# A change to a kernel

A Trainium2 kernel in raw Bass. Each change is traced through the code before it is run; then its result is given, and at the end why.

## The inputs

From the reference program:

~~~python
D_MODEL = 2048
BATCH = 1
SEQ = 256
DEPTH = 1
HEAD_DIM = 64
SCALE = HEAD_DIM ** -0.5
Q_BLOCK = 128
NORM_EPS = 1e-6
NEG = -1e30
TINY = 1e-30
DIL_GROUPS = ((128, 1), (512, 4), (2048, 16))
N_DIL_GROUPS = 3
A_HEADS = 8
A_WIDTH = A_HEADS * HEAD_DIM
B_HEADS = 16
B_KV_GROUPS = 2
B_HEADS_PER_GROUP = B_HEADS // B_KV_GROUPS
CMP_LEN = 32
CMP_STRIDE = 16
CMP_HIDDEN = 256
SEL_LEN = 64
SEL_TOPK = 16
SEL_LOCAL = 2
FORCED_SCORE = 1e6
WIN = 512
B_WIDTH = B_HEADS * HEAD_DIM
C_HEADS = 8
C_VDIM = 2 * HEAD_DIM
C_WIDTH = C_HEADS * C_VDIM
N_BUCKETS = 32
BIAS_MAX_DIST = 2048
N_BIAS_A = N_DIL_GROUPS * A_HEADS
N_BIAS_HEADS = N_BIAS_A + B_HEADS + C_HEADS
D_FF = 4 * D_MODEL
N_BRANCHES = 3
IN_SPLITS = (
    3 * N_DIL_GROUPS * A_HEADS * HEAD_DIM,
    B_HEADS * HEAD_DIM,
    6 * B_KV_GROUPS * HEAD_DIM,
    3 * B_HEADS,
    C_HEADS * 2 * HEAD_DIM,
    C_HEADS * 2 * HEAD_DIM,
    C_HEADS * C_VDIM,
    N_BRANCHES * D_MODEL,
)
IN_COLS = sum(IN_SPLITS)
def setup_inputs(seed: int = 0) -> dict:
    key = jax.random.key(seed)
    ks = jax.random.split(key, 24)
    f32 = jnp.float32
    L = DEPTH
    def w(k, shape, fan_in):
        return jax.random.normal(k, shape, f32) * fan_in ** -0.5
    def gain(k, shape):
        return 1.0 + 0.02 * jax.random.normal(k, shape, f32)
    return {
        "x": jax.random.normal(ks[0], (BATCH, SEQ, D_MODEL), f32),
        "rel_bias": 0.2 * jax.random.normal(ks[1], (N_BUCKETS, N_BIAS_HEADS), f32),
        "w_in": w(ks[2], (L, D_MODEL, IN_COLS), D_MODEL),
        "cmp_k_pos": 0.2 * jax.random.normal(ks[3], (L, CMP_LEN, HEAD_DIM), f32),
        "cmp_v_pos": 0.2 * jax.random.normal(ks[4], (L, CMP_LEN, HEAD_DIM), f32),
        "cmp_k_w1": w(ks[5], (L, CMP_LEN * HEAD_DIM, CMP_HIDDEN), CMP_LEN * HEAD_DIM),
        "cmp_k_w2": w(ks[6], (L, CMP_HIDDEN, HEAD_DIM), CMP_HIDDEN),
        "cmp_v_w1": w(ks[7], (L, CMP_LEN * HEAD_DIM, CMP_HIDDEN), CMP_LEN * HEAD_DIM),
        "cmp_v_w2": w(ks[8], (L, CMP_HIDDEN, HEAD_DIM), CMP_HIDDEN),
        "diff_lambda": 0.1 * jax.random.normal(ks[9], (L, 4, HEAD_DIM), f32),
        "diff_norm": gain(ks[10], (L, C_VDIM)),
        "w_branch_a": w(ks[11], (L, A_WIDTH, D_MODEL), A_WIDTH),
        "w_branch_b": w(ks[12], (L, B_WIDTH, D_MODEL), B_WIDTH),
        "w_branch_c": w(ks[13], (L, C_WIDTH, D_MODEL), C_WIDTH),
        "w_out": w(ks[14], (L, D_MODEL, D_MODEL), D_MODEL),
        "norm_mix_pre": gain(ks[15], (L, D_MODEL)),
        "norm_mix_post": gain(ks[16], (L, D_MODEL)),
        "norm_mlp_pre": gain(ks[17], (L, D_MODEL)),
        "norm_mlp_post": gain(ks[18], (L, D_MODEL)),
        "w_up": w(ks[19], (L, D_MODEL, D_FF), D_MODEL),
        "w_down": w(ks[20], (L, D_FF, D_MODEL), D_FF),
    }
def setup_inputs(seed=0):
    import zlib
    import numpy as np
    out = dict(_drawn_inputs(seed))
    spreads = {}
    factors = {'cmp_k_pos': 78.403,
     'diff_lambda': 3.712,
     'diff_norm': 3.6,
     'norm_mix_post': 10.626,
     'norm_mlp_pre': 36.152,
     'norm_mlp_post': 60.346,
     'cmp_v_pos': 2.842}
    for name, (base, spread) in spreads.items():
        noise = np.random.default_rng([zlib.crc32(name.encode()), seed]).standard_normal(out[name].shape)
        drawn = base * np.exp(spread * noise) if base else spread * noise
        out[name] = jnp.asarray(drawn.astype(out[name].dtype))
    for name, factor in factors.items():
        out[name] = (out[name] * factor).astype(out[name].dtype)
    return out
~~~

## The kernel

This version passes the check below. Parts that the changes do not touch are left out, as marked.

~~~python
import math
from collections import namedtuple
from contextlib import ExitStack
import concourse.bass as bass
from concourse import mybir
from concourse.alu_op_type import AluOpType as ALU
F32 = mybir.dt.float32
F32R = mybir.dt.float32r
ACT = mybir.ActivationFunctionType
AX = mybir.AxisListType.X
P = 128
D = 2048
SEQ = 256
HD = 64
DFF = 8192
KC = D // P
W = 512
UR = 2
RING = 4
# ... lines 20 to 22 left out
TINY = 1e-30
NEG = -1e30
LAM_INIT = 0.8 - 0.6
NCMP = 15
CSTRIDE = 16
A_Q, A_K, A_V = 0, 1536, 3072
B_Q, B_KV = 4608, 5632
C_Q, C_K, C_V = 6448, 7472, 8496
M_G = 9520
B_LAST = 304
CH = KC // UR
ORDER = [("qk_a", 6, CH), ("v_a", 3, CH), ("q_b", 2, CH), ("kv_b", 2, CH), ("qk_c", 4, CH), ("v_c", 2, CH),
         ("gate", 12, CH), ("branch", 4, 10), ("out", 4, CH),
         ("up0", 8, CH), ("down0", 4, 16), ("up1", 8, CH), ("down1", 4, 16)]
U0, C0 = {}, {}
_u = _c0 = 0
for _n, _c, _k in ORDER:
    U0[_n], C0[_n] = _u, _c0
    _u += _c * _k
# ... lines 42 to 49 stand in the diff
for _n, _c, _k in ORDER:
    V0[_n], S0[_n], T0[_n] = _v, _s, _t
    _v += _c * V_OF.get(_n, 1)
    _s += _c * S_OF.get(_n, 1)
    _t += _c * T_OF.get(_n, 1)
STORE_AT = 3
Pair = namedtuple("Pair", "kind s t o q_tile k_tile row row_step out first last")
def attention_pairs():
    pairs = []
    for k in range(4):
        for g in range(3):
            pairs.append(Pair("a", 9 * k + g, 9 * k + 9 + g, 9 * k + 10 + g, 4 * g + k, 4 * g + k, 8 * g + 2 * k, 1,
                              k, g == 0, g == 2))
    for q in range(16):
        h, br = q // 2, q % 2
        pairs.append(Pair("b", 38 + 3 * q, 41 + 3 * q, 44 + 3 * q, h, h // 4 + 2 * br, 24 + 2 * h, 1,
                          4 + h, br == 0, br == 1))
    for h in range(8):
        pairs.append(Pair("c", 89 + 5 * h, 94 + 5 * h, 99 + 5 * h, h, h, 40 + h, 0, 12 + h, True, True))
# ... lines 69 to 89 left out
def stage_steps(n):
    return 6 + sum(slot < n for slot in STAGE_T)
def pairs_transposed(n):
    return sum(pr.t < n for pr in PAIRS)
FIRST = "first"
MID_ORDER = [(0, 0), (0, 1), (1, 0), (1, 1), (0, 2), (1, 2), (0, 3), (1, 3)]
MID_READY = {tb: n + 1 for n, tb in enumerate(MID_ORDER)}
class Pos:
    def __init__(self, k, per=0, i=0):
        self.k, self.per, self.i = k, per, i
    def __add__(self, n):
        return Pos(self.k + n, self.per, self.i)
    def count(self, n=0):
        if isinstance(self.i, int):
            return self.k + n + self.per * self.i
        return self.i * self.per + (self.k + n)
    def loads(self):
        r = 16 * (self.k // RING + 1)
        if isinstance(self.i, int):
            return r + 16 * (self.per // RING) * self.i
        return self.i * (16 * (self.per // RING)) + r
def wait(eng, sem, value):
    if not (isinstance(value, int) and value <= 0):
        eng.wait_ge(sem, value)
def trunk(nc, x, rel_bias, w_in, cmp_k_pos, cmp_v_pos, cmp_k_w1, cmp_k_w2, cmp_v_w1, cmp_v_w2, diff_lambda,
# ... lines 115 to 121 left out
    def sem(name):
        if name not in sems:
            sems[name] = ctx.enter_context(nc.semaphore(name))
        return sems[name]
# ... lines 126 to 170 left out
    w_hi = put("ring", "w_hi", [P, RING, UR, W], F32R)
    w_lo = put("ring", "w_lo", [P, RING, UR, W], F32R)
# ... lines 173 to 189 left out
    u_hi = put("u", "u_hi", [P, 32, SEQ], F32R, at=0)
    u_lo = put("u", "u_lo", [P, 32, SEQ], F32R, at=32768)
# ... lines 192 to 227 left out
    ps = ctx.enter_context(nc.psum_tensor("ps", [P, 8, 512], F32))
# ... lines 229 to 240 left out
    def value(p, s, d):
# ... lines 242 to 253 left out
    def _(sp):
        def load(u, slot, view, kc, col, cols=W):
            wait(sp, sem("lo_ready"), u.count(1 - RING))
            sp.dma_start(raw[:, slot, :, 0:cols], view[:, kc:kc + UR, bass.ds(col, cols)]).then_inc(
                sem(f"raw_loaded{slot}"), 16)
        def chunk(u, view, kc, n, col, cols=W, s0=0):
# ... lines 260 to 288 left out
        def store_gates(c):
            sp.wait_ge(sem("evac_s"), Pos(S0["gate"] + 2, 2, c).count())
# ... lines 291 to 298 left out
        def load_gates(n, b):
            sp.wait_ge(sem("gates_stored"), 16 * (4 * b + n + 1))
            wait(sp, sem("merge_done"), n - 1)
# ... lines 302 to 326 left out
        def down(h, i):
# ... lines 328 to 340 left out
    def _(pool):
# ... lines 342 to 354 left out
        for p, pr in enumerate(PAIRS):
            for d in range(2):
                m = 2 * p + d
                wait(pool, sem("logits_ready"), m - 3)
# ... lines 359 to 374 left out
        pool.dma_start(gain_row[:, :], bass.AP(norm_mix_post.tensor, 0, [[0, P], [1, D]])).then_inc(sem("gain_loaded"), 16)
# ... lines 376 to 378 left out
        pool.wait_ge(sem("evac_v"), V0["up0"])
        pool.dma_start(gain_row[:, :], bass.AP(norm_mlp_post.tensor, 0, [[0, P], [1, D]])).then_inc(sem("gain_loaded"), 16)
    @block.tensor
    def _(pe):
        def unit(u, slot, hi, lo, kc, pair, cols=W, first=False, last=False, free=None):
            pe.wait_ge(sem("lo_ready"), u.count(1))
            for t in range(2):
                if free is not None:
                    for name, value in free[t]:
                        wait(pe, sem(name), value)
                acc = ps[:, 2 * pair + t, 0:cols]
                for k in range(UR):
                    tok = slice(t * P, (t + 1) * P)
                    a, b = first and k == 0, last and k == UR - 1
                    pe.matmul(acc, hi[:, kc + k, tok], w_hi[:, slot, k, 0:cols], start=a, stop=False)
                    pe.matmul(acc, hi[:, kc + k, tok], w_lo[:, slot, k, 0:cols], start=False, stop=False)
                    mm = pe.matmul(acc, lo[:, kc + k, tok], w_hi[:, slot, k, 0:cols], start=False, stop=b)
                if last and t == 0:
                    mm.then_inc(sem("half_done"), 1)
            mm.then_inc(sem("unit_used"), 1)
        def chunk(u, n, hi, lo, kc, pair, cols=W, s0=0, between=(), free=None, before_last=None, ends=True):
            for j in range(n):
                if before_last and j == n - 2:
                    before_last()
                unit(u + j, (s0 + j) % RING, hi, lo, kc + UR * j, pair, cols, j == 0, ends and j == n - 1,
                     free if j == 0 else None)
# ... lines 405 to 410 stand in the diff
            tok = slice(t * P, (t + 1) * P)
            for j in range(first, n):
                if before and j in before:
                    before[j]()
                pe.wait_ge(sem("lo_ready"), (u + j).count(1))
                slot, c = (u + j).k % RING, kc + UR * j
                for k in range(UR):
                    a, b = j == 0 and k == 0, j == n - 1 and k == UR - 1
                    pe.matmul(ps[:, t, :], hi[:, c + k, tok], w_hi[:, slot, k, :], start=a, stop=False)
                    pe.matmul(ps[:, t, :], hi[:, c + k, tok], w_lo[:, slot, k, :], start=False, stop=False)
                    mm = pe.matmul(ps[:, t, :], lo[:, c + k, tok], w_hi[:, slot, k, :], start=False, stop=b)
                if t == 0 and j == n - 1:
                    mm.then_inc(sem("half_done"), 1)
                if t == 1:
                    mm.then_inc(sem("unit_used"), 1)
        def transposed(t, source, ready):
            for name, value in ready:
                wait(pe, sem(name), value)
            wait(pe, sem("tevac_v"), t.count())
            wait(pe, sem("tevac_s"), t.count())
# ... lines 431 to 435 left out
        def first_chunk(k, u, src, ready, free, also=None):
            def pair(g):
                ready(g)
                wait(pe, sem(f"h_lo{k}"), 2 * (g - 3))
                for c in range(2):
                    for t in range(2):
                        kc = 2 * g + c
                        tr = pe.transpose(ps[:, 2 + g % 4, 256 * c + P * t:256 * c + P * t + P],
                                          src[:, t, kc * P:(kc + 1) * P], ident[:, :])
# ... lines 445 to 449 left out
            for j in range(CH):
                pe.wait_ge(sem(f"h_lo{k}"), 2 * j + 2)
                unit(u + j, j % RING, h_hi, h_lo, UR * j, 0, W, j == 0, j == CH - 1, free if j == 0 else None)
# ... lines 453 to 469 left out
        def tiles_out(t, slot, name, n, per=0, i=0):
            e, es = Pos(V0[name] + n, per, i), Pos(S0[name] + n, per, i)
            return lambda: transposed(t, stage_tiles(slot), [("evac_v", e.count()), ("evac_s", es.count())])
        def qk(name, i, between):
            chunk(Pos(U0[name], 2 * CH, i), CH, h_hi, h_lo, 0, 0, between=between, free=pair_free(name, -1, i))
            chunk(Pos(U0[name] + CH, 2 * CH, i), CH, h_hi, h_lo, 0, 1, free=pair_free(name, 0, i),
                  between=[tiles_out(Pos(T0[name], 2, i), 0, name, 1, 2, i)])
        def values(name, i, between=()):
# ... lines 478 to 492 left out
        def slot_half(n, t):
            c, s = divmod(n, CH)
            cols = B_LAST if c == 3 else W
            pe.wait_ge(sem("lo_ready"), XS + n + 1)
            if s == 0:
                if c == 0:
                    pe.wait_ge(sem(("evac_v", "evac_s")[t]), (V0, S0)[t]["q_b"])
                elif t:
                    name, value = taken(c - 1, 0)
                    pe.wait_ge(sem(name), value)
# ... lines 503 to 505 left out
                else:
                    name, value = taken(c - 2, 1)
                    pe.wait_ge(sem(name), value)
            acc, tok, slot = ps[:, slot_bank(c, t), 0:cols], slice(t * P, (t + 1) * P), n % RING
            for k in range(UR):
                kc = UR * s + k
                pe.matmul(acc, h_hi[:, kc, tok], w_hi[:, slot, k, 0:cols], start=kc == 0, stop=False)
                pe.matmul(acc, h_hi[:, kc, tok], w_lo[:, slot, k, 0:cols], start=False, stop=False)
                mm = pe.matmul(acc, h_lo[:, kc, tok], w_hi[:, slot, k, 0:cols], start=False, stop=kc == KC - 1)
            if t:
                mm.then_inc(sem("unit_used"), 1)
            elif s == CH - 1:
                mm.then_inc(sem("half_done"), 1)
        def late_tiles(n):
            t = STAGE_T[n]
            if t in STAGE_CHUNK:
                c = STAGE_CHUNK[t]
                pe.wait_ge(sem("evac_v"), V0["q_b"] + c + 1)
                pe.wait_ge(sem("evac_s"), S0["q_b"] + c + 1)
# ... lines 525 to 529 left out
            wait(pe, sem("pt_copied0"), min(before, NAB))
            wait(pe, sem("pt_copied1"), before)
# ... lines 532 to 538 left out
        def scores(p):
# ... lines 540 to 542 left out
            for d in range(2):
                wait(pe, sem("logits_ready"), 2 * p + d - 1)
# ... lines 545 to 552 left out
        def transposes(p):
# ... lines 554 to 559 left out
            for d in range(2) if pr.kind != "c" else (1,):
                wait(pe, sem(f"pt_copied{d}"), p)
# ... lines 562 to 565 left out
        def outputs(p):
# ... lines 567 to 569 left out
            if pr.first:
                wait(pe, sem("o_taken"), pr.out)
            if pr.kind == "c":
# ... lines 573 to 575 left out
                mm = pe.matmul(ps[:, bank, P:2 * P], pt[:, 2 * P:3 * P], value(p, 1, 0), start=False, stop=True)
            else:
# ... lines 578 to 580 left out
                for s in range(2):
                    for d in range(2):
                        pt = p_t[:, 2 * (p % 2) + d, :]
                        mm = pe.matmul(ps[64 * d:64 * d + 64, bank, P * s:2 * P], value(p, s, d),
                                       pt[:, 0:2 * P] if s == 0 else pt[:, 2 * P:3 * P],
                                       start=pr.first and s == 0, stop=pr.last and s == 1)
            mm.then_inc(sem("pv_done"), 1)
        def compress_first(v):
# ... lines 589 to 593 left out
            for c in range(KC):
                strip = slice(32 * (c % 4), 32 * (c % 4) + 32)
                mm = pe.matmul(ps[strip, 2 + v, 0:256], blocks_t[:, v, c, :], (w1k, w1v)[v][:, c, :],
                               start=c < 4, stop=c >= KC - 4)
            mm.then_inc(sem("hidden_rows"), 1)
# ... lines 599 to 605 left out
        def compress2():
# ... lines 607 to 611 left out
            for g in range(2):
                for hc in range(2):
                    mm = pe.matmul(ps[:, 3, 64 + 64 * g:128 + 64 * g],
                                   hid_v[:, hc, g, :, :].rearrange("p a n -> p (a n)"), w2v[:, hc, :],
                                   start=hc == 0, stop=hc == 1)
            mm.then_inc(sem("compressed_mm"), 1)
        def cmp_scores():
            pe.wait_ge(sem("compressed"), 1)
            pe.wait_ge(sem("o_split_lo"), 6)
            for t in range(2):
                for h in range(8):
                    mm = pe.matmul(ps[:, 4 + t, 2 * NCMP * h:2 * NCMP * (h + 1)], q_b[:, h, t * P:(t + 1) * P],
                                   kc_diag[:, h // 4, :, :].rearrange("p a n -> p (a n)"), start=True, stop=True)
            mm.then_inc(sem("cmp_scores"), 1)
# ... lines 626 to 633 left out
        def cmp_outputs():
            pe.wait_ge(sem("cmp_pt_copied"), 1)
            for h in range(8):
                q, e = h // 2, h % 2
                mm = pe.matmul(ps[:, 2 + h // 2, 256 * (h % 2):256 * (h % 2) + 256],
                               vc_diag[:, q // 2, 2 * e:2 * e + 2, :].rearrange("p a n -> p (a n)"),
                               cmp_pt[:, 2 * q:2 * q + 2, :].rearrange("p a n -> p (a n)"), start=True, stop=True)
            mm.then_inc(sem("cmp_pv"), 1)
        def output_transposes(j):
# ... lines 643 to 645 left out
            wait(pe, sem("o_split_lo"), j + 1 if j >= 2 else 0)
# ... lines 647 to 655 left out
        for n in range(NSLOT):
# ... lines 657 to 660 left out
            elif s not in (1, CH - 1):
# ... lines 662 to 668 left out
                outputs(O_SLOT[n])
            if n in S_SLOT:
                scores(S_SLOT[n])
            for f in pe_steps.get(n - B0, ()):
                f()
        pe.wait_ge(sem("o_split_lo"), 10)
        pe.wait_ge(sem("evac_s"), S0["branch"])
        for n in range(4):
            for b in range(3):
                before = sum(BR_UNITS[:b])
                t = Pos(T0["branch"] + n - 1)
                between = [] if (n == 0 or b != 1) else [
                    lambda t=t, n=n: transposed(t, lambda q, h: br_stage[:, (n - 1) % 2, h, q * P:(q + 1) * P],
                                                [("merge_done", n)])]
                chunk(Pos(U0["branch"] + 10 * n + before), BR_UNITS[b], o_hi, o_lo, BR_KC[b], b,
                      s0=(10 * n + before) % RING, between=between,
                      free=[[("evac_v", V0["branch"] + 2 * (3 * n + b - 3) + 1 + h if n else 0)] for h in range(2)])
        def plain(name, i, n, hi, lo, between=(), before_last=None):
            if name.startswith("down") and isinstance(i, int):
# ... lines 688 to 697 stand in the diff
            before_last=lambda: pe.wait_ge(sem("tevac_v"), T0["out"]))
        with pe.Fori(1, 3) as i:
            plain("out", i, CH, h_hi, h_lo)
        def mid_pair(n):
            halves, g = ([n // 4], n % 4) if n < 8 else ([0, 1], n - 4)
            for t in halves:
                pe.wait_ge(sem("mid_ready"), MID_READY[t, g // 2])
            wait(pe, sem("h_lo2"), 2 * (n - 3))
            for c in range(2):
                for t in halves:
                    kc = 2 * g + c
                    tr = pe.transpose(ps[:, 2 + g % 4, 256 * c + P * t:256 * c + P * t + P],
                                      mid[:, t, kc * P:(kc + 1) * P], ident[:, :])
            tr.then_inc(sem("h_t2"), 1)
        u3 = Pos(U0["out"] + 3 * CH)
        chunk(u3, 4, h_hi, h_lo, 0, 0, free=[[("evac_v", V0["out"] + 5 + t)] for t in range(2)], ends=False)
        half_pass(u3, CH, h_hi, h_lo, 0, 0, 4)
        half_pass(u3, CH, h_hi, h_lo, 0, 1, 4, {7: lambda: [mid_pair(0), mid_pair(1)]})
        def up_first():
            u = Pos(U0["up0"])
            for t in range(2):
                for j in range(4):
                    pe.wait_ge(sem("h_lo2"), 2 * (4 * t + j) + 2)
                    pe.wait_ge(sem("lo_ready"), (u + j).count(1))
                    if j == 0:
                        pe.wait_ge(sem("evac_v"), V0["up0"] - 1 + t)
                        pe.wait_ge(sem("evac_s"), S0["up0"] - 1 + t)
                    for k in range(UR):
                        kc, tok = UR * j + k, slice(t * P, (t + 1) * P)
                        pe.matmul(ps[:, t, :], h_hi[:, kc, tok], w_hi[:, j, k, :], start=kc == 0, stop=False)
                        pe.matmul(ps[:, t, :], h_hi[:, kc, tok], w_lo[:, j, k, :], start=False, stop=False)
                        mm = pe.matmul(ps[:, t, :], h_lo[:, kc, tok], w_hi[:, j, k, :], start=False, stop=False)
                    if t == 1:
                        mm.then_inc(sem("unit_used"), 1)
                    for n in ({0: [2], 1: [3], 2: [4, 5]}, {0: [6], 1: [7], 2: [8], 3: [9]})[t].get(j, ()):
                        mid_pair(n)
            for j in range(4, CH):
                pe.wait_ge(sem("h_lo2"), 2 * (j + 4) + 2)
                unit(u + j, j % RING, h_hi, h_lo, UR * j, 0, W, False, j == CH - 1)
                if j + 2 < CH:
                    mid_pair(j + 6)
        def up_tiles(name, c, i):
            e = Pos(V0[name] + c + 1, 2, i)
            return lambda: transposed(Pos(T0[name] + c, 2, i), lambda q, h: up_stage[:, c % 2, h, q * P:(q + 1) * P],
                                      [("evac_v", e.count())])
        def up(name, i, between):
            for c in range(2):
# ... lines 745 to 751 stand in the diff
                chunk(Pos(U0[name] + CH * c, 2 * CH, i), CH, h_hi, h_lo, 0, c, free=free,
                      between=between if c == 0 else [up_tiles(name, 0, i)])
        for h in range(2):
            up(f"up{h}", 0, ())
            with pe.Fori(1, 4) as i:
                up(f"up{h}", i, [up_tiles(f"up{h}", -1, i)])
            plain(f"down{h}", 0, 16, u_hi, u_lo, [up_tiles(f"up{h}", -1, 4)],
                  before_last=lambda h=h: pe.wait_ge(sem("tevac_v"), T0[f"down{h}"]))
            with pe.Fori(1, 4 - h) as i:
                plain(f"down{h}", i, 16, u_hi, u_lo)
        u3 = Pos(U0["down1"] + 48)
        chunk(u3, 12, u_hi, u_lo, 0, 0, free=[[("evac_v", V0["down1"] + 5 + t)] for t in range(2)], ends=False)
        half_pass(u3, 16, u_hi, u_lo, 0, 0, 12)
        half_pass(u3, 16, u_hi, u_lo, 0, 1, 12)
        pe.wait_ge(sem("unit_used"), UNITS)
    @block.scalar
    def _(act):
        def split(u, slot):
            if isinstance(u.count(), int) and u.count() >= UNITS:
                return
            act.wait_ge(sem(f"raw_loaded{slot}"), u.loads())
            wait(act, sem("unit_used"), u.count(1 - RING))
            act.activation(w_hi[:, slot, :, :], raw[:, slot, :, :], ACT.Copy).then_inc(sem("hi_ready"), 1)
        def chunk(u, n, s0=0, after=None, early=None):
            for j in range(n):
                if early and j == n - 1:
                    early()
                split(u + (j + LEAD), (s0 + j + LEAD) % RING)
                for f in (after or {}).get(j, ()):
                    f()
        def copy_out(dst, pair, e, scale=None):
            u_done, count = e
            act.wait_ge(sem("unit_used"), u_done)
            act.activation(dst, ps[:, 2 * pair + 1, 0:dst.shape[-1]], ACT.Copy,
                           scale=1.0 if scale is None else scale).then_inc(sem("evac_s"), 1)
        def t_out(t, dst):
            act.wait_ge(sem("transposed"), t.count(1))
            act.activation(dst, ps[:, T_BANK + 1, :].rearrange("p (a n) -> p a n", a=2), ACT.Copy).then_inc(
                sem("tevac_s"), 1)
        def t_split(t, dst, scale=1.0):
            act.wait_ge(sem("transposed"), t.count(1))
            act.activation(dst, ps[:, T_BANK:T_BANK + 2, :].rearrange("p b (a n) -> p (b a) n", a=2), ACT.Copy,
# ... lines 794 to 799 left out
        def first_chunk(k, u, src, ready):
            def pair(g):
                act.wait_ge(sem(f"h_t{k}"), g + 1)
                for c in range(2):
                    kc = 2 * g + c
                    act.activation(h_hi[:, kc, :], ps[:, 2 + g % 4, 256 * c:256 * c + 256], ACT.Copy,
                                   scale=columns[:, 8 * k + kc:8 * k + kc + 1]).then_inc(sem(f"h_hi{k}"), 1)
# ... lines 807 to 814 left out
            for j in range(CH):
# ... lines 816 to 820 left out
                wait(act, sem(f"squared{k}"), j)
                square(k, t, slice(b, b + 1), src[:, t, W * b:W * b + W]).then_inc(sem(f"squared{k}"), 1)
# ... lines 823 to 842 left out
        def values(name, i, dst, after=None):
# ... lines 844 to 854 left out
        def evacuate(c):
            act.wait_ge(sem("unit_used"), XS + CH * (c + 1))
            scale = rstd_q[:, 1:2] if c in (0, 1, 4, 6) else rstd_s
            cols = B_LAST if c == 3 else W
            if c >= 8:
                act.wait_ge(sem("pv_done"), NA)
            dst = v_c[:, 1, W * (c - 8):W * (c - 7)] if c >= 8 else stage[:, c % 2, 1, 0:cols]
            act.activation(dst, ps[:, slot_bank(c, 1), 0:cols], ACT.Copy, scale=scale).then_inc(sem("evac_s"), 1)
# ... lines 863 to 868 left out
        def gate_tanh(c, h):
            if h == 0:
                act.wait_ge(sem("half_done"), C0["gate"] + c + 1)
                wait(act, sem("gates_stored"), 16 * c)
            else:
                act.wait_ge(sem("unit_used"), U0["gate"] + CH * (c + 1))
            act.activation(stage[:, 0, h, :], ps[:, slot_bank(c + 10, h), :], ACT.Tanh, scale=rstd_half[:, h:h + 1]).then_inc(
                sem("evac_s"), 1)
        def pt_copy(p):
            act.wait_ge(sem("pt_ready1"), p + 1)
            wait(act, sem("pv_done"), p - 1)
            act.activation(p_t[:, 2 * (p % 2) + 1, :], ps[:, 5, 0:384], ACT.Copy).then_inc(sem("pt_copied1"), 1)
        def exps(p):
# ... lines 882 to 884 left out
            for d in range(2):
                m = 2 * p + d
                act.wait_ge(sem("logits_ready"), m + 1)
                for t in range(2):
# ... lines 889 to 893 left out
                    part = logits[:, m % 8, row_part(t)]
                    e = act.activation(part, part, ACT.Exp, bias=top, scale=-1.0, accum_out=total)
                e.then_inc(sem("exps_done"), 1)
        def scale(p):
# ... lines 898 to 901 left out
            for t in range(2):
                part = logits[:, (2 * p + d) % 8, row_part(t)]
# ... lines 904 to 906 left out
        def take(p):
# ... lines 908 to 910 left out
            if pr.kind == "a":
                act.wait_ge(sem("table_stored"), 16)
                act.activation(o_at[:, pr.out, :], src, ACT.Copy).then_inc(sem("o_taken"), 1)
            elif pr.kind == "b":
                act.activation(o_bt[:, pr.out - 4, :], src, ACT.Copy).then_inc(sem("o_taken"), 1)
# ... lines 916 to 937 left out
        def o_split(q):
            if q < 2:
                act.wait_ge(sem("hidden_rows"), 2)
                act.activation(o_hi[:, 2 * q:2 * q + 2, :], o_at[:, 2 * q:2 * q + 2, :], ACT.Copy).then_inc(
                    sem("o_split_hi"), 1)
            elif q < 6:
# ... lines 944 to 946 left out
                act.activation(o_hi[:, 8 + 2 * q:10 + 2 * q, :], ps[:, C_BANKS[q % 2], :].rearrange("p (a n) -> p a n", a=2),
                               ACT.Copy, scale=c_gain[:, 0:1]).then_inc(sem("o_split_hi"), 1)
            else:
                act.wait_ge(sem("b_ready"), q - 5)
                act.activation(o_hi[:, 2 * q - 8:2 * q - 6, :], o_bt[:, 2 * q - 12:2 * q - 10, :], ACT.Copy).then_inc(
# ... lines 952 to 979 left out
        def product_squares(name, k, i):
            for t in range(2):
                if k == 1:
                    if t == 0:
                        act.wait_ge(sem("half_done"), Pos(C0[name], 1, i).count(1))
                    else:
                        act.wait_ge(sem("unit_used"), Pos(U0[name], CH, i).count(CH))
                    src = ps[:, t, :]
                else:
                    act.wait_ge(sem("evac_v"), Pos(V0[name] + t + 1, 2, i).count())
                    src = y[:, t, bass.ds(i * W, W)]
                act.wait_ge(sem("evac_s"), Pos(S0[name] + t, 2, i).count())
                square(k, t, bass.ds(i, 1), src).then_inc(sem("evac_s"), 1)
# ... lines 993 to 1000 left out
        def out_squares(t):
            if t == 0:
                act.wait_ge(sem("half_done"), C0["out"] + 4)
            else:
                act.wait_ge(sem("unit_used"), U0["up0"])
            act.wait_ge(sem("evac_s"), S0["up0"] - 2 + t)
            square(1, t, slice(3, 4), ps[:, t, :]).then_inc(sem("evac_s"), 1)
# ... lines 1008 to 1010 left out
        def mid_pair(n):
            halves, g = (slice(P * (n // 4), P * (n // 4) + P), n % 4) if n < 8 else (slice(0, SEQ), n - 4)
            act.wait_ge(sem("h_t2"), n + 1)
            for c in range(2):
                kc = 2 * g + c
                act.activation(h_hi[:, kc, halves], ps[:, 2 + g % 4, 256 * c + halves.start:256 * c + halves.stop],
                               ACT.Copy, scale=columns[:, 16 + kc:17 + kc]).then_inc(sem("h_hi2"), 1)
        def mid_square(n):
            t, b = MID_ORDER[n]
            act.wait_ge(sem("mid_ready"), n + 1)
            wait(act, sem("squared2"), n)
            square(2, t, slice(b, b + 1), mid[:, t, W * b:W * b + W]).then_inc(sem("squared2"), 1)
        u3, u4 = Pos(U0["out"] + 3 * CH), Pos(U0["up0"])
        for j in range(5):
            split(u3 + (j + LEAD), (j + LEAD) % RING)
# ... lines 1026 to 1041 left out
        for j in range(4, CH + LEAD):
            split(u4 + j, j % RING)
            if j + 2 < 12:
                mid_pair(j + 2)
            if j - 2 < 8:
                mid_square(j - 2)
        root_step(2)
        act.wait_ge(sem("rstd_steps2"), 7)
        def up(name, i, h):
            u, t = Pos(U0[name], 2 * CH, i), Pos(T0[name], 2, i)
            def relu(c):
                act.wait_ge(sem("half_done"), Pos(C0[name] + c + 1, 2, i).count())
                act.activation(up_stage[:, c, 0, :], ps[:, 2 * c, :], ACT.Relu, scale=rstd[:, 2, 0:1]).then_inc(sem("evac_s"), 1)
                act.wait_ge(sem("unit_used"), (u + CH * (c + 1)).count())
                act.activation(up_stage[:, c, 1, :], ps[:, 2 * c + 1, :], ACT.Relu, scale=rstd[:, 2, 1:2]).then_inc(sem("evac_s"), 1)
            if not (name == "up0" and isinstance(i, int)):
                chunk(u, CH, after={2: [lambda: t_split(t + (-1), u_hi[:, bass.ds(i * 8 - 4, 4), :])]}
                      if not isinstance(i, int) else None)
            relu(0)
            chunk(u + CH, CH, after={2: [lambda: t_split(t, u_hi[:, bass.ds(i * 8, 4), :])]})
            relu(1)
        def down(h, i):
# ... lines 1064 to 1073 stand in the diff
            with act.Fori(1, 4) as i:
                up(f"up{h}", i, h)
            down(h, 0)
            with act.Fori(1, 4 - h) as i:
                down(h, i)
        u3 = Pos(U0["down1"] + 48)
        for j in range(13):
            split(u3 + (j + LEAD), (j + LEAD) % RING)
        for t in range(2):
            act.wait_ge(sem("evac_v"), V0["down1"] + 7 + t)
            act.wait_ge(sem("evac_s"), S0["down1"] + 6 + t)
            square(3, t, slice(3, 4), y[:, t, 3 * W:4 * W]).then_inc(sem("evac_s"), 1)
            act.wait_ge(sem("rstd_steps3"), 7 * t + 2)
            act.activation(root[:, 3, t:t + 1], mean[:, 3, t:t + 1], ACT.Sqrt).then_inc(sem("root3"), 1)
    @block.vector
    def _(dve):
        def split(u, slot):
            if isinstance(u.count(), int) and u.count() >= UNITS:
                return
            dve.wait_ge(sem("hi_ready"), u.count(1))
            wait(dve, sem("unit_used"), u.count(1 - RING))
            dve.tensor_tensor(w_lo[:, slot, :, :], raw[:, slot, :, :], w_hi[:, slot, :, :].bitcast(F32),
                              ALU.subtract).then_inc(sem("lo_ready"), 1)
        def chunk(u, n, s0=0, after=None, early=None):
            for j in range(n):
                if early and j == n - 1:
                    early()
                split(u + (j + LEAD), (s0 + j + LEAD) % RING)
                for f in (after or {}).get(j, ()):
                    f()
        def copy_out(dst, pair, half_done, scale=None):
            dve.wait_ge(sem("half_done"), half_done)
            src = ps[:, 2 * pair, 0:dst.shape[-1]]
            if scale is None:
                dve.tensor_copy(dst, src).then_inc(sem("evac_v"), 1)
            else:
                dve.tensor_scalar(dst, src, scale, None, ALU.mult).then_inc(sem("evac_v"), 1)
# ... lines 1111 to 1128 left out
        def rstd_first(k, name, value):
            dve.wait_ge(sem(name), value)
# ... lines 1131 to 1142 left out
        def first_chunk(k, u, also):
            def pair(g):
                dve.wait_ge(sem(f"h_hi{k}"), 2 * g + 2)
                for c in range(2):
                    kc = 2 * g + c
# ... lines 1148 to 1168 left out
        def make_table():
            dve.wait_ge(sem("table_mm"), 1)
            dve.tensor_tensor(table[:, :], ps[0:48, 6, :], dmask[:, :], ALU.add).then_inc(sem("table_ready"), 1)
# ... lines 1172 to 1174 left out
        for n in range(2):
            dve.tensor_tensor_reduce(lam_prod[:, n, :], lam_rows[:, 2 * n, :], lam_rows[:, 2 * n + 1, :], 1.0, 0.0,
                                     ALU.mult, ALU.add, lam2[:, n:n + 1]).then_inc(sem("lam_steps"), 1)
# ... lines 1178 to 1189 left out
        def values(name, i, dst, after=None):
# ... lines 1191 to 1194 left out
        dve.scalar_tensor_tensor(neg_lam[:, :], lam2[:, 3:4], -LAM_INIT, lam2[:, 2:3], ALU.add, ALU.subtract).then_inc(
# ... lines 1196 to 1201 left out
        def evacuate(c):
            dve.wait_ge(sem("half_done"), C0["q_b"] + c + 1)
            scale = rstd_q[:, 0:1] if c in (0, 1, 4, 6) else rstd_v
            cols = B_LAST if c == 3 else W
            if c >= 8:
                dve.wait_ge(sem("pv_done"), NA)
            dst = v_c[:, 0, W * (c - 8):W * (c - 7)] if c >= 8 else stage[:, c % 2, 0, 0:cols]
            dve.tensor_scalar(dst, ps[:, slot_bank(c, 0), 0:cols], scale, None, ALU.mult).then_inc(sem("evac_v"), 1)
# ... lines 1210 to 1215 left out
        def double(slot, cols, first):
            for h in range(2):
                for a in range(2):
                    last = dve.tensor_copy(dup[:, h, first:first + cols // HD, a, :],
# ... lines 1220 to 1223 left out
        def double_first():
            dve.wait_ge(sem("evac_v"), V0["kv_b"] + 1)
            dve.wait_ge(sem("evac_s"), S0["kv_b"] + 1)
# ... lines 1227 to 1229 left out
        def double_second():
            dve.wait_ge(sem("evac_v"), V0["kv_b"] + 2)
            dve.wait_ge(sem("evac_s"), S0["kv_b"] + 2)
            double(1, 128, 6).then_inc(sem("dup_ready"), 1)
            dve.tensor_copy(v_b[:, :, 1, :], stage[:, 1, :, 128:256]).then_inc(sem("v_b_copied"), 1)
            for h in range(2):
                last = dve.tensor_copy(head_gates[:, h, :, :], stage[:, 1, h, 256:304].rearrange("p (h b) -> p b h", b=3))
            last.then_inc(sem("bgate_steps"), 1)
# ... lines 1238 to 1242 left out
        def block_part(n):
# ... lines 1244 to 1250 left out
            dve.tensor_tensor(blocks_t[half, v, :, NCMP * g:NCMP * g + NCMP], src,
                              pos.to_broadcast([64, KC, NCMP]), ALU.add).then_inc(sem("blocks_ready"), 1)
        def add_bias(p):
            pr = PAIRS[p]
            dve.wait_ge(sem("table_ready"), 1)
            wait(dve, sem("pt_ready1"), p - 3)
            for d in range(2):
# ... lines 1258 to 1260 left out
                for t in range(2):
# ... lines 1262 to 1265 left out
                    rows = bias[:, m % 4, P - 1::-1] if t == 0 else bias[:, m % 4, ::-1]
# ... lines 1267 to 1292 left out
        def scale(p):
            pr = PAIRS[p]
            dve.wait_ge(sem("exps_done"), 2 * p + 1)
            for t in range(2):
                part = logits[:, 2 * p % 8, row_part(t)]
                by = a_tot[:, p // 3 % 2, 2 * t:2 * t + 1] if pr.kind == "a" else coef[:, p % 2, t, 0:1]
                last = dve.tensor_scalar(part, part, by, None, ALU.mult)
            last.then_inc(sem("probs_ready0"), 1)
        def difference(p):
            dve.wait_ge(sem("probs_ready1"), p + 1)
            for t in range(2):
                first, second = logits[:, 2 * p % 8, row_part(t)], logits[:, (2 * p + 1) % 8, row_part(t)]
                last = dve.scalar_tensor_tensor(first, second, coef[:, p % 2, t, 1:2], first, ALU.mult, ALU.add)
            last.then_inc(sem("probs_ready0"), 1)
        def pt_copy(p):
            dve.wait_ge(sem("pt_ready0"), p + 1)
            wait(dve, sem("pv_done"), p - 1)
# ... lines 1310 to 1339 left out
        def gelu_second():
            dve.wait_ge(sem("gelu_tanh"), 1)
            h, e = hid[:, 0, :], hid[:, 2, :]
            dve.scalar_tensor_tensor(hid_k[:, :, :].rearrange("p a n -> p (a n)"), e[:, 0:60], 1.0, h[:, 0:60],
                                     ALU.add, ALU.mult).then_inc(sem("gelu_ready"), 1)
# ... lines 1345 to 1351 left out
        def compressed():
            dve.wait_ge(sem("compressed_mm"), 1)
            for q in range(4):
                part = slice(32 * q, 32 * q + 32)
                dve.tensor_scalar(vc_diag[part, :, q, :], ps[part, 3, 64:192].rearrange("p (g n) -> p g n", g=2), 0.5,
                                  None, ALU.mult)
            for a in range(2):
                part = slice(64 * a, 64 * a + 64)
                last = dve.tensor_scalar(kc_diag[part, :, a, :], ps[part, 3, 0:30].rearrange("p (g n) -> p g n", g=2),
                                         0.5, None, ALU.mult)
            last.then_inc(sem("compressed"), 1)
        def cmp_first():
            dve.wait_ge(sem("cmp_scores"), 1)
            for t in range(2):
                last = dve.tensor_tensor(
                    cmp_l[:, t, :, :], ps[:, 4 + t, 0:16 * NCMP].rearrange("p (h n) -> p h n", h=16),
                    bmask[:, t, :].rearrange("p (a n) -> p a n", a=1).to_broadcast([P, 16, NCMP]), ALU.add)
            last.then_inc(sem("cmp_steps"), 1)
# ... lines 1370 to 1394 left out
        def cmp_fourth(js):
            dve.wait_ge(sem("cmp_pv"), 1)
            for j in js:
                o = o_bt[:, 2 * j:2 * j + 2, :].rearrange("p a n -> p (a n)")
                dve.tensor_tensor(o, ps[:, 2 + j, :], o, ALU.add).then_inc(sem("b_ready"), 1)
# ... lines 1400 to 1448 left out
        def merge(n, b):
            dve.wait_ge(sem(f"gates_loaded{n % 2}_{b}"), 16 * (n // 2 + 1))
            dst = br_stage[:, n % 2, :, :] if b == 0 else br_tmp[:, :, :]
            for h in range(2):
                if h == 0:
                    dve.wait_ge(sem("half_done"), C0["branch"] + 3 * n + b + 1)
                else:
                    dve.wait_ge(sem("unit_used"), U0["branch"] + 10 * n + sum(BR_UNITS[:b + 1]))
                dve.scalar_tensor_tensor(dst[:, h, :], gates_in[:, n % 2, b, h, :], 1.0, ps[:, 2 * b + h, :], ALU.add,
                                         ALU.mult).then_inc(sem("evac_v"), 1)
            if b == 0:
                return
            dve.wait_ge(sem("evac_v"), V0["branch"] + 2 * (3 * n + b + 1))
            whole = br_stage[:, n % 2, :, :]
            add = dve.tensor_tensor(whole, whole, br_tmp[:, :, :], ALU.add)
            add.then_inc(sem("merge_done" if b == 2 else "merge_steps"), 1)
# ... lines 1465 to 1476 left out
        def out_chunk(i):
            def gained_half(t):
                dve.wait_ge(sem("evac_s"), Pos(S0["out"] + t + 1, 2, i).count())
                dve.tensor_tensor(y[:, t, bass.ds(i * W, W)], ps[:, t, :], gain_row[:, bass.ds(i * W, W)], ALU.mult
                                  ).then_inc(sem("evac_v"), 1)
# ... lines 1482 to 1487 left out
        def residual(k, b, ready):
            for t in range(2):
                cols = slice(W * b, W * b + W)
                dve.scalar_tensor_tensor(mid[:, t, cols], y[:, t, cols], rstd[:, k, t:t + 1], mid[:, t, cols],
                                         ALU.mult, ALU.add).then_inc(sem(ready), 1)
        def half_first(t):
            dve.wait_ge(sem("evac_s"), S0["up0"] - 1 + t)
# ... lines 1495 to 1506 left out
        def last_gained(t):
            if t == 0:
                dve.wait_ge(sem("half_done"), C0["out"] + 4)
            else:
                dve.wait_ge(sem("unit_used"), U0["up0"])
            dve.tensor_tensor(y[:, t, 3 * W:4 * W], ps[:, t, :], gain_row[:, 3 * W:4 * W], ALU.mult).then_inc(
                sem("evac_v"), 1)
        def mid_part(n):
            t, b = MID_ORDER[n]
            if b == 3:
                dve.wait_ge(sem("evac_v"), V0["up0"] - 1 + t)
            else:
                dve.wait_ge(sem("evac_v"), V0["up0"] - 2)
            cols = slice(W * b, W * b + W)
            dve.scalar_tensor_tensor(mid[:, t, cols], y[:, t, cols], rstd[:, 1, t:t + 1], mid[:, t, cols],
                                     ALU.mult, ALU.add).then_inc(sem("mid_ready"), 1)
        def mid_pair(n):
            halves, g = (slice(P * (n // 4), P * (n // 4) + P), n % 4) if n < 8 else (slice(0, SEQ), n - 4)
            dve.wait_ge(sem("h_hi2"), 2 * n + 2)
            for c in range(2):
                kc = 2 * g + c
# ... lines 1528 to 1555 left out
        for j in range(4, CH + LEAD):
            split(u4 + j, j % RING)
# ... lines 1558 to 1563 left out
        def up(name, i):
            u, t, es = Pos(U0[name], 2 * CH, i), Pos(T0[name], 2, i), Pos(S0[name], 4, i)
            def square(c):
                dve.wait_ge(sem("evac_s"), es.count(2 * c + 2))
                dve.tensor_tensor(up_stage[:, c, :, :], up_stage[:, c, :, :], up_stage[:, c, :, :], ALU.mult).then_inc(
                    sem("evac_v"), 1)
            def group(t, first):
                return {2: [lambda: t_split(t, u_lo[:, bass.ds(first, 4), :], u_hi[:, bass.ds(first, 4), :])]}
            if not (name == "up0" and isinstance(i, int)):
                chunk(u, CH, after=None if isinstance(i, int) else group(t + (-1), i * 8 - 4))
            square(0)
            chunk(u + CH, CH, after=group(t, i * 8))
            square(1)
        def gained(i):
            dve.wait_ge(sem("evac_s"), Pos(S0["down1"] + 2, 2, i).count())
            part = y[:, :, bass.ds(i * W, W)]
            dve.tensor_tensor(part, part, gain_row[:, bass.ds(i * W, W)].rearrange("p (a n) -> p a n", a=1)
                              .to_broadcast([P, 2, W]), ALU.mult).then_inc(sem("gained"), 1)
        def down(h, i):
            u = Pos(U0[f"down{h}"], 16, i)
            after = {}
            if isinstance(i, int) and i == 0:
                after[2] = [lambda: t_split(Pos(T0[f"down{h}"] - 1), u_lo[:, 28:32, :], u_hi[:, 28:32, :])]
# ... lines 1587 to 1604 stand in the diff
                up(f"up{h}", i)
            down(h, 0)
            if h == 1:
                dve.wait_ge(sem("gain_loaded"), 32)
            with dve.Fori(1, 4 - h) as i:
                down(h, i)
        u3 = Pos(U0["down1"] + 48)
        for j in range(13):
            split(u3 + (j + LEAD), (j + LEAD) % RING)
            if j == 3:
                gained(2)
        dve.wait_ge(sem("gained"), 3)
        for t in range(2):
            if t == 0:
                dve.wait_ge(sem("half_done"), C0["down1"] + 4)
            else:
                dve.wait_ge(sem("unit_used"), UNITS)
            part = y[:, t, 3 * W:4 * W]
            dve.tensor_tensor(part, ps[:, t, :], part, ALU.add).then_inc(sem("evac_v"), 1)
            dve.wait_ge(sem("evac_v"), V0["down1"] + 7 + t)
            dve.tensor_tensor(last_y[:, t, :], part, gain_row[:, 3 * W:4 * W], ALU.mult).then_inc(sem("gained"), 1)
            dve.wait_ge(sem("evac_s"), S0["down1"] + 7 + t)
            a, b, c, n, q = (v[:, 3, t:t + 1] for v in (inv, newton, rstd, mean, ssq))
            chain("rstd_steps3", [
                lambda: dve.tensor_reduce(q, ssq_parts[:, 3, t, :], AX, ALU.add),
                lambda: dve.tensor_scalar(n, q, 1.0 / D, EPS, ALU.mult, ALU.add)])
            dve.wait_ge(sem("root3"), t + 1)
            chain("rstd_steps3", [
# ... lines 1633 to 1635 left out
                lambda: dve.tensor_scalar(b, b, -0.5, 1.5, ALU.mult, ALU.add),
                lambda: dve.tensor_tensor(c, a, b, ALU.mult)])
            dve.wait_ge(sem("gained"), 4 + t)
            for q4 in range(4):
                cols = slice(W * q4, W * q4 + W)
                src = y[:, t, cols] if q4 < 3 else last_y[:, t, :]
                dve.scalar_tensor_tensor(mid[:, t, cols], src, c, mid[:, t, cols], ALU.mult, ALU.add).then_inc(
# ... lines 1643 to 1679 left out
~~~

## The check

Each version is built for the chip and then run in the instruction-level simulator with its race detector on. The run must end, and the outputs must be finite and agree with the reference within bounds. A version can fail by a data race, a semaphore race, a deadlock, NaN or inf, wrong values, a read of memory that it has not written, or a refusal by the build. The simulator fills memory that was never written with NaN and refuses most reads of bytes that still belong to an earlier tile.

## Change 1, to the kernel above

~~~diff
--- before.py
+++ after.py
@@ -42,8 +42,8 @@
     _c0 += 3 * _c if _n == "branch" else _c
 UNITS = _u
 UNITS_BEFORE_BRANCH = U0["branch"]
-V_OF = {"gate": 0, "branch": 6, "out": 2, "down1": 2}
-S_OF = {"branch": 0, "out": 2, "down1": 2, "gate": 2, "up0": 2, "up1": 2}
+V_OF = {"gate": 0, "branch": 6, "out": 2, "down0": 2, "down1": 2}
+S_OF = {"branch": 0, "out": 2, "down0": 0, "down1": 2, "gate": 2, "up0": 2, "up1": 2}
 T_OF = {"v_a": 0, "v_c": 0, "gate": 0, "out": 0, "down0": 0, "down1": 0}
 V0, S0, T0 = {}, {}, {}
 _v = _s = _t = 0
@@ -405,6 +405,29 @@
                 if j == 1:
                     for f in between:
                         f()
+        def row_unit(u, slot, kc, first=False, last=False, free=None):
+            pe.wait_ge(sem("lo_ready"), u.count(1))
+            for t in range(2):
+                if free is not None:
+                    for name, value in free[t]:
+                        wait(pe, sem(name), value)
+                tok = slice(t * P, (t + 1) * P)
+                for k in range(UR):
+                    a, b = first and k == 0, last and k == UR - 1
+                    for r in range(2):
+                        rows = slice(64 * r, 64 * r + 64)
+                        pe.matmul(ps[:, 4 * r + t, :], u_hi[rows, kc + k, tok], w_hi[rows, slot, k, :], start=a, stop=False)
+                    for r in range(2):
+                        rows = slice(64 * r, 64 * r + 64)
+                        pe.matmul(ps[:, 4 * r + t, :], u_hi[rows, kc + k, tok], w_lo[rows, slot, k, :], start=False,
+                                  stop=False)
+                    for r in range(2):
+                        rows = slice(64 * r, 64 * r + 64)
+                        mm = pe.matmul(ps[:, 4 * r + t, :], u_lo[rows, kc + k, tok], w_hi[rows, slot, k, :], start=False,
+                                       stop=b)
+                if last and t == 0:
+                    mm.then_inc(sem("half_done"), 1)
+            mm.then_inc(sem("unit_used"), 1)
         def half_pass(u, n, hi, lo, kc, t, first=0, before=None, free=()):
             for name, value in free:
                 wait(pe, sem(name), value)
@@ -688,10 +711,17 @@
                 free = [[("evac_s", S0[name] - 3)], [("evac_s", S0[name] - 2)]]
             elif name == "out" and isinstance(i, int):
                 free = [[("evac_v", V0[name] - 5)], [("evac_v", V0[name] - 4)]]
-            elif name in ("out", "down1"):
+            else:
                 free = [[("evac_v", Pos(V0[name] + h, 2, i).count(-1))] for h in range(2)]
-            else:
-                free = [[("evac_v", Pos(V0[name], 1, i).count())], [("evac_s", Pos(S0[name], 1, i).count())]]
+            if name == "down0":
+                for j in range(n):
+                    if before_last and j == n - 2:
+                        before_last()
+                    row_unit(Pos(U0[name], n, i) + j, j % RING, UR * j, j == 0, j == n - 1, free if j == 0 else None)
+                    if j == 1:
+                        for f in between:
+                            f()
+                return
             chunk(Pos(U0[name], n, i), n, hi, lo, 0, 0, free=free, between=between, before_last=before_last)
         plain("out", 0, CH, h_hi, h_lo, [lambda: transposed(
             Pos(T0["branch"] + 3), lambda q, h: br_stage[:, 1, h, q * P:(q + 1) * P], [("merge_done", 4)])],
@@ -745,7 +775,7 @@
                 e = Pos(S0[name] + 2 * (c - 2), 4, i)
                 free = [[("evac_s", e.count(1 + h))] for h in range(2)]
                 if isinstance(i, int):
-                    free = [[("evac_v", V0[name])], [("evac_s", S0[name])]] if c == 0 else None
+                    free = [[("evac_v", V0[name] - 1 + t)] for t in range(2)] if c == 0 else None
                 if name == "up0" and isinstance(i, int) and c == 0:
                     up_first()
                     continue
@@ -1064,10 +1094,7 @@
             u = Pos(U0[f"down{h}"], 16, i)
             chunk(u, 16, after={2: [lambda: t_split(Pos(T0[f"down{h}"] - 1), u_hi[:, 28:32, :])]}
                   if isinstance(i, int) and i == 0 else None)
-            if h == 0:
-                act.wait_ge(sem("unit_used"), u.count(16))
-                act.activation(y[:, 1, bass.ds(i * W, W)], ps[:, 1, :], ACT.Copy).then_inc(sem("evac_s"), 1)
-            else:
+            if h == 1:
                 product_squares("down1", 3, i)
         for h in range(2):
             up(f"up{h}", 0, h)
@@ -1587,18 +1614,17 @@
             elif h == 1:
                 after[3] = [lambda: gained(i - 1)]
             def evacuate(t):
-                if h == 0:
-                    copy_out(y[:, 0, bass.ds(i * W, W)], 0, Pos(C0["down0"], 1, i).count(1))
-                    return
                 if t == 0:
-                    dve.wait_ge(sem("half_done"), Pos(C0["down1"], 1, i).count(1))
+                    dve.wait_ge(sem("half_done"), Pos(C0[f"down{h}"], 1, i).count(1))
                 else:
                     dve.wait_ge(sem("unit_used"), u.count(16))
                 part = y[:, t, bass.ds(i * W, W)]
+                if h == 0:
+                    dve.tensor_tensor(part, ps[:, t, :], ps[:, 4 + t, :], ALU.add).then_inc(sem("evac_v"), 1)
+                    return
                 dve.tensor_tensor(part, ps[:, t, :], part, ALU.add).then_inc(sem("evac_v"), 1)
             chunk(u, 16, after=after, early=lambda: evacuate(0))
-            if h == 1:
-                evacuate(1)
+            evacuate(1)
         for h in range(2):
             up(f"up{h}", 0)
             with dve.Fori(1, 4) as i:
~~~

### Trace

1. The hunks, in order.
   - (a) `V_OF["down0"]` goes from the default 1 to 2 and `S_OF["down0"]` from the default to 0. Every later V0 and S0 shifts.
   - (b) `row_unit` is new. It splits K into partitions 0-63 (r=0, bank t) and 64-127 (r=1, bank 4+t), so it writes PSUM banks 0, 1, 4, 5, and it increments `half_done` and `unit_used`.
   - (c) `plain`: the loop form of down0 takes the 2-per-chunk evac_v wait and calls `row_unit`.
   - (d) `up` with integer i waits on evac_v at `V0[name] - 1 + t`.
   - (e) ScalarE no longer copies bank 1 into `y[:, 1]` for down0.
   - (f) VectorE evacuates both halves of down0 with `tensor_tensor(part, ps[:, t, :], ps[:, 4 + t, :], ALU.add)`.

2. Counters, hunk (a). Does each down0 chunk now give two evac_v and no evac_s? `evacuate(0)` runs as `early`, and `evacuate(1)` is now unconditional. Each does one `.then_inc(sem("evac_v"), 1)`, so four chunks give 8, matching 2 × 4. The ScalarE increment under `if h == 0` is gone, matching 0. `half_done` still rises once per chunk (`if last and t == 0`) and `unit_used` once per unit, so C0 and U0 hold.

3. Waits in `plain`, hunk (c). For i = 0 the integer "down" arm gives evac_s at `S0[name] - 3` and `S0[name] - 2`. up0 gives four evac_s per trip: two from relu(0), two from relu(1). With S0["down0"] the total after the last trip, S0-3 is relu(0) having read bank 0 and S0-2 having read bank 1. Both banks are free.
   For i = 1, `Pos(V0+h, 2, 1).count(-1)` is V0+1 for t=0 and V0+2 for t=1, the two evacuations of chunk 0. For i = 3 it is V0+5 and V0+6, the evacuations of chunk 2. Each VectorE evacuation reads bank t and bank 4+t together, so one wait covers both banks of that half.

4. Who used banks 4 and 5 before the first down0 trip? `mid_pair` transposes into `ps[:, 2 + g % 4, ...]`, that is banks 2 to 5. In `up_first`, j = 7 waits `h_lo2` for 2*(7+4)+2 = 24, which is all 12 pairs at two each. They are evacuated long before down0. up itself uses pairs 0 and 1, banks 0 to 3.
   The T_BANK definition is left out. The branch chunks use pairs 0 to 2 (banks 0-5) with transposes between them, which is consistent with T_BANK lying above bank 5, but the line is not printed.

5. Row tiling. K is 64 rows at start partition 0 or 64, both allowed row positions. hi, lo and w slices share the same `rows`. The two row tiles write different banks (t and 4+t), so the row-tile bank conflict does not arise between them. The r = 0 and r = 1 products of the same k add to the full K=128 sum, and `start=a` is set only on the first matmul of each bank. `stop=b` falls on the final lo matmul of both. The increment sits on the last r=1 matmul; the Trainium skill's TensorE page says matmuls finish in program order even with tiles overlapping, so it covers bank t as well.

6. Hunk (d). For up1, i = 0: t = 0 waits V0["up1"]-1, the seventh down0 evacuation (bank 0 and bank 4 of chunk 3). t = 1 waits V0["up1"], the eighth (banks 1 and 5). For up0 the value is computed and then skipped by `up_first(); continue`.

7. Could the evacuation deadlock? At j = 15 VectorE waits `half_done` C0+i+1, then does its look-ahead split, then waits `u.count(16)`. PE needs lo_ready only up to unit 15. The look-ahead of LEAD (value not printed) already applies in down1, whose evacuation has this same order of calls. With LEAD at least 1, unit 15 was split at j = 14 or earlier, so PE can finish both halves.

8. Hunk (e). The removed waits are `unit_used u.count(16)` on ScalarE. Its data, `y[:, 1]`, is now written by VectorE, which waits the same count itself. The reader in down1, `tensor_tensor(part, ps[:, t, :], part, ...)`, is on VectorE too, with all of up1 and its semaphore waits between.

9. Operands of hunk (f). The instruction's in0 is `ps[:, t, :]` and in1 is `ps[:, 4 + t, :]`. `ps` comes from `nc.psum_tensor("ps", [P, 8, 512], F32)`, so both tensor inputs lie in PSUM. Is that legal for VectorE? The Trainium skill's PSUM page says a VectorE instruction may take at most one tensor input from PSUM; given two, trn2 reads the second as zeros and raises no error. Neither input is a pointer scalar, nor is this one of the excepted match pairs. Every PSUM-reading two-tensor VectorE instruction printed outside the change pairs PSUM with SBUF, for example `merge` (with `gates_in`), `cmp_fourth` (with `o`), the down1 add (with `part`), `make_table` (with `dmask`).
   The rule is therefore broken on every down0 chunk, i = 0 to 3, both halves. It is a property of the operands, visible when the instruction is built.

10. What follows if the instruction is built anyway? On the chip the r=1 sum in banks 4 and 5 would count as zero, so y would lose half of the contraction of down0: finite but wrong values. Whether the builder refuses it is not stated by the skill page, which reports what the silicon does. A refusal, if the builder checks operands, comes before any run.

11. Weighing. The counts, banks, waits and row tiles close. The one fault is certain on every schedule: a VectorE add with both tensor inputs in PSUM. The forecast is that the build refuses it as an operand choice the hardware does not allow. Wrong values are the runner-up should it be let through with the second input read as zero; a pass remains possible only if neither the build nor the simulator models the rule.

Verdict before the run: the build refuses it (chance of passing: 13 in 100).

### Result

The version was refused by the build.

~~~text
AssertionError: tensor_tensor: in0 and in1 cannot both be in PSUM; an instruction reads at most one non-scalar input from PSUM (copy one to SBUF first)
  line 1626, in down: chunk(u, 16, after=after, early=lambda: evacuate(0))
  line 1127, in chunk: early()
  line 1626, in <lambda>: chunk(u, 16, after=after, early=lambda: evacuate(0))
  line 1623, in evacuate: dve.tensor_tensor(part, ps[:, t, :], ps[:, 4 + t, :], ALU.add).then_inc(sem("evac_v"), 1)
~~~

## Trying a fix

Step 9 found it: the message's `in0` and `in1` are `ps[:, t, :]` and `ps[:, 4 + t, :]` at line 1623. One bank must reach SBUF first; `part` is the natural place, with a counted wait before the add reads it.

~~~diff
--- before.py
+++ after.py
@@ -1621,5 +1621,7 @@
                 part = y[:, t, bass.ds(i * W, W)]
                 if h == 0:
-                    dve.tensor_tensor(part, ps[:, t, :], ps[:, 4 + t, :], ALU.add).then_inc(sem("evac_v"), 1)
+                    dve.tensor_copy(part, ps[:, t, :]).then_inc(sem("row_copied"), 1)
+                    dve.wait_ge(sem("row_copied"), Pos(t + 1, 2, i).count())
+                    dve.tensor_tensor(part, ps[:, 4 + t, :], part, ALU.add).then_inc(sem("evac_v"), 1)
                     return
                 dve.tensor_tensor(part, ps[:, t, :], part, ALU.add).then_inc(sem("evac_v"), 1)
~~~

Each instruction now reads one PSUM tensor. `row_copied` rises twice per chunk, so `2 * i + t + 1` names this half's copy; `evac_v` still rises once per half, after both banks are read, and the counts of hunk (a) stand. The new risks are one more semaphore and what the refusal hid: the build's view of the 64-row products and the users of banks 4 and 5 in left-out lines. Both look sound, so a pass is likely. Chance of passing: 80 in 100.

The patched version passed the check.

The run confirms that the refusal is gone and that nothing behind it fails the check; the patched version was not run on a chip. The patch cures the fault: each PSUM bank is read by its own VectorE instruction. It gives up the one-instruction join, adding a copy and a wait per half. ScalarE, which copied `ps[:, 1, :]` into `y[:, 1]` before the change, could make the copy instead, under a count that VectorE waits for; that was not tried.

## Why change 1 failed

The PSUM page of the Trainium skill allows a VectorE instruction one tensor input from PSUM, pointer scalars aside, and the build enforces this on the operands, so no semaphore value or schedule plays a part. Before the change down0 had a single sum per half, evacuated by `copy_out` and a ScalarE copy, one PSUM source each; the down1 add pairs its bank with a slice of `y`.

On a chip. The build refuses this version, so no program exists and nothing reaches a chip.

The trace in hindsight. Step 9 decided it and holds: it traced both operands to `ps` and applied the limit of one PSUM input. Step 10 left open whether the builder enforces that limit; the run settles that it does. Steps 4 and 7 leaned on `T_BANK` and `LEAD`, whose definitions are left out. The patched version keeps the row tiles, banks 0, 1, 4 and 5 and the changed waits, and it passed, so neither doubt led to a failure in the simulator.

To carry over. When a change adds or alters a VectorE instruction that reads PSUM, such as one that joins two partial sums, check that it takes at most one non-scalar input from PSUM; if one input is copied to SBUF first, check the wait between that copy and the add.
